# A change to a kernel

A Trainium2 kernel in raw Bass. Each change is traced through the code before it is run; then its result is given, and at the end why.

## The inputs

From the reference program:

~~~python
D_MODEL = 1024
BATCH = 1
SEQ = 512
DEPTH = 4
N_MIXERS = 3
N_A = (DEPTH + 2) // N_MIXERS
N_B = (DEPTH + 1) // N_MIXERS
N_C = DEPTH // N_MIXERS
DA_HEADS = 8
DA_HEAD_DIM = 64
DA_QK = 2 * DA_HEADS * DA_HEAD_DIM
DA_V = DA_HEADS * 2 * DA_HEAD_DIM
HG_EXPAND = 128
HG_HEADS = D_MODEL // HG_EXPAND
HG_KDIM = HG_EXPAND
HG_VDIM = D_MODEL // HG_HEADS
HG_FDIM = HG_HEADS * HG_KDIM
HG_CHUNK = 64
SW_Q_HEADS = 16
SW_KV_HEADS = 2
SW_HEAD_DIM = 64
SW_GROUP = SW_Q_HEADS // SW_KV_HEADS
SW_WINDOW = 128
SW_IN = SW_Q_HEADS * SW_HEAD_DIM + 2 * SW_KV_HEADS * SW_HEAD_DIM
N_BUCKETS = 32
MAX_DISTANCE = 128
N_BIAS_HEADS = 16
BLOCK = 128
D_FF = 4 * D_MODEL
PLE_DIM = 256
ALPHA = (2 * DEPTH) ** 0.25
BETA = (8 * DEPTH) ** -0.25
LN_EPS = 1e-5
RMS_EPS = 1e-6
DEPTH_2 = 1
CHUNK = 64
RET_HEADS = 4
RET_DK = 128
RET_DV = 256
RET_QK_WIDTH = RET_HEADS * RET_DK
RET_V_WIDTH = RET_HEADS * RET_DV
LRU_WIDTH = 1024
LRU_BLOCKS = 4
LRU_BLOCK = LRU_WIDTH // LRU_BLOCKS
LRU_CONV = 4
def setup_inputs(seed=0):
    out = dict(first_inputs(seed))
    for name, value in second_inputs(seed + 1).items():
        if name != "x":
            out[name + "_2"] = value
    return out
def setup_inputs(seed=0):
    import zlib
    import numpy as np
    out = dict(_drawn_inputs(seed))
    spreads = {}
    factors = {'hg_lower_bound': 8.0,
     'da_subln': 8.0,
     'hg_gnorm': 8.0,
     'sw_sinks': 8.0,
     'norm1_w_2': 3.611,
     'merge_gate_b_2': 8.0,
     'ret_gn_w_2': 22.941,
     'lru_conv_b_2': 9.074,
     'lru_b_r_2': 40.6,
     'lru_b_i_2': 27.887,
     'norm2_w_2': 12.755,
     'ffn_conv_b_2': 18.694,
     'norm_f_w_2': 8.097}
    for name, (base, spread) in spreads.items():
        noise = np.random.default_rng([zlib.crc32(name.encode()), seed]).standard_normal(out[name].shape)
        drawn = base * np.exp(spread * noise) if base else spread * noise
        out[name] = jnp.asarray(drawn.astype(out[name].dtype))
    for name, factor in factors.items():
        out[name] = (out[name] * factor).astype(out[name].dtype)
    return out
~~~

## The kernel

This version passes the check below. Parts that the changes do not touch are left out, as marked.

~~~python
import math
from contextlib import ExitStack
import numpy as np
import concourse.bass as bass
from concourse import mybir
F32 = mybir.dt.float32
F32R = mybir.dt.float32r
I32 = mybir.dt.int32
ALU = mybir.AluOpType
ACT = mybir.ActivationFunctionType
P = 128
S = 512
D = 1024
KT = D // P
# ... lines 15 to 27 left out
class Plan:
# ... lines 29 to 33 left out
        self.at = {}
    def stage(self, name, slabs, rels, order=None):
        s0, u0 = len(self.slabs), len(self.unit_rel)
        self.at[name] = (s0, u0)
# ... lines 38 to 44 left out
    def released(self, unit):
        e = self.unit_rel[unit]
        return e, sum(r == e for r in self.unit_rel[:unit + 1])
# ... lines 48 to 81 left out
PLAN = make_plan()
N_SLABS = len(PLAN.slabs)
X_GEN = {}
G_GEN = {}
# ... lines 86 to 93 left out
    at = 0
# ... lines 95 to 102 left out
class Own:
    def __init__(self, own):
        self.own, self.n, self.at, self.reg, self.per = own, {}, None, None, {}
    def sig(self, sem=None):
        sem = self.own if sem is None else sem
        self.n[sem.name] = self.n.get(sem.name, 0) + 1
        self.at = sem
        return sem, 1
    def others(self, sem, n):
        self.n[sem.name] = self.n.get(sem.name, 0) + n
    def value(self, sem):
        v = self.n.get(sem.name, 0)
        return v + self.reg * self.per.get(sem.name, 0) if self.reg is not None and self.per.get(sem.name, 0) else v
# ... lines 116 to 118 left out
        self.reg, self.per, self.n0, self.at = reg, {s.name: k for s, k in per.items()}, dict(self.n), None
# ... lines 120 to 124 left out
        self.reg, self.per, self.at = None, {}, None
def build(nc, stream, xin, pin, pos, vecs, relb, onehot, eye, swap, picks, decay, resets, out):
    with ExitStack() as ctx:
# ... lines 128 to 144 left out
        ones = place("ones", [P, P])
        swapm = place("swapm", [P, P])
# ... lines 147 to 150 left out
        arena = (top[0] + 31) // 32 * 32
        class Arena:
            def __init__(self, at=0):
                self.at = arena + at
            def __call__(self, name, shape, dt=F32):
                t = place(name, shape, dt, at=self.at)
                self.at += (int(np.prod(shape[1:])) * 4 + 31) // 32 * 32
                return t
        a = Arena()
        s1 = a("s1", [P, 2, S])
        s2 = a("s2", [P, 2, S])
        sq = a("sq", [P, 2, 2, S])
# ... lines 163 to 166 left out
        ln_end = a.at - arena
        a = Arena(ln_end)
        rl = a("rl", [P, 2, S])
        hid = a("hid", [P, 2, S])
        po = a("po", [P, KT, S])
# ... lines 172 to 175 left out
        a = Arena()
# ... lines 177 to 187 left out
        a = Arena()
# ... lines 189 to 199 left out
        hg_x = a("hg_x", [P, 4, P])
        hsq = a("hsq", [P, S])
        hrs = a("hrs", [P, S])
        hon = a("hon", [P, S])
        a = Arena()
        sw_k = a("sw_k", [P, 2, S])
        sw_v = a("sw_v", [P, 4, P])
        sw_q = a("sw_q", [P, 2, 2, S])
        sw_b = a("sw_b", [P, 2, 4, 256])
        sw_s = a("sw_s", [P, 2, 4, 256])
# ... lines 210 to 220 stand in the diff
        rt_o = a("rt_o", [P, 2, S])
# ... lines 222 to 232 stand in the diff
        lu = a("lu", [P, 2, S])
        li = a("li", [P, 2, S])
        a = Arena(ln_end)
        cv = a("cv", [P, 2, S])
        hid2 = a("hid2", [P, 2, S])
        fin = a("fin", [P, KT, S])
        a = Arena()
# ... lines 240 to 246 stand in the diff
        proj = ctx.enter_context(nc.psum_tensor("proj", [P, 4, S], F32))
        mix = ctx.enter_context(nc.psum_tensor("mix", [P, 4, S], F32))
        table = nc.dram_tensor("bias_table", [16, 1280], F32).ap()
        bias_da = nc.dram_tensor("bias_da", [16, P, S], F32).ap()
        bias_sw = nc.dram_tensor("bias_sw", [16, P, 256], F32).ap()
        def sem(name):
            return ctx.enter_context(nc.semaphore(name))
        raw_in = [sem("raw_in_even"), sem("raw_in_odd")]
        split_done = sem("split_done")
        pool_own = sem("pool_own")
        unit_done = sem("unit_done")
        rel = {"act": sem("banks_read_act"), "dve": sem("banks_read_dve")}
        xh_ready, xl_ready = sem("xh_ready"), sem("xl_ready")
        gh_ready, gl_ready = sem("gh_ready"), sem("gl_ready")
        act_own, dve_own = sem("act_own"), sem("dve_own")
        loaded = sem("loaded")
        table_out, biased = sem("table_out"), sem("biased")
        m = {}
        def M(name):
            if name not in m:
                m[name] = sem(name)
            return m[name]
        for name in ("start_pe start_act start_dve relu_done hid_done s1_done sq_done s2_done stats mean_read msq_read "
# ... lines 270 to 272 left out
                     "kdup kcopy rot_in rot_mm rot_done decay_in rsc rmul rav ro_copied rst rn_done sinks_done "
                     "bias_in0 bias_in1 sw_bias0 sw_bias1 hi_even hg_ln hg_f hg_fardiff hg_farexp hg_av sw_scores sw_masked sw_negmax sw_expd sw_attn "
                     "sw_transposed sw_at_copied sw_av sw_out sw_hi sw_lo pos_in trig z_ret r_mean rvar rstdd tap tap2 gelu2 stored "
# ... lines 276 to 278 left out
        def col(name, j=0, n=1):
            return vec[:, VEC[name] + j:VEC[name] + j + n]
        @block.sync
        def _(sp):
# ... lines 283 to 295 left out
            sp.wait_ge(M("stored"), KT * 16)
        @block.gpsimd
        def _(pool):
            def split(slot, raw_value, split_value, unit_value):
                pool.wait_ge(raw_in[slot], raw_value)
                if unit_value is not None:
                    pool.wait_ge(unit_done, unit_value)
                nc.gpsimd.tensor_tensor(whi[:, slot, 0], raw[:, slot, 0], one[:, 0:1].to_broadcast([P, 256]), ALU.mult).then_inc(pool_own, 1)
                nc.gpsimd.tensor_scalar(whi[:, slot, 1:], raw[:, slot, 1:], 1.0, 0.0, ALU.mult, ALU.add).then_inc(pool_own, 1)
# ... lines 305 to 307 left out
            def low_parts(l, gen):
                for k in range(KT):
                    pool.wait_ge(M("ln_full"), 8 * l + k + 1)
                    pool.wait_ge(*((xh_ready, 4 * gen + k // 2 + 1) if k % 2 else (M("ln_h"), 4 * l + k // 2 + 1)))
# ... lines 312 to 339 left out
        def _(pe):
# ... lines 341 to 345 left out
            def begin_unit(u, slab_value=None, rel_wait="static"):
                pe.wait_ge(split_done, PLAN.unit_slab[u] + 1 if slab_value is None else slab_value)
                if rel_wait == "static":
                    if u >= 2:
                        e, v = PLAN.released(u - 2)
                        pe.wait_ge(rel[e], v)
                elif rel_wait is not None:
                    pe.wait_ge(*rel_wait)
            def feature_chunk(u, k, kn, w0, operand):
                slot = PLAN.unit_slab[u] % 2
                oh, ol = operand
                for j in range(2):
                    c = slice(j * P, (j + 1) * P)
                    last = passes(proj[:, 2 * (u % 2) + j, :], (whi[:, slot, w0 + k, c], wlo[:, slot, w0 + k, c]),
                                  (oh[:, k, :], ol[:, k, :]), k == 0, k == kn - 1)
                return last
            def token_chunk(u, k, kn, operand, c0=0, width=256, banks=(0, 1)):
                slot = PLAN.unit_slab[u] % 2
                oh, ol = operand
                per = 4 // len(banks)
                for st in range(4):
                    o = proj[:, 2 * (u % 2) + banks[st // per], (st % per) * width:(st % per + 1) * width]
                    t = slice(st * P, (st + 1) * P)
                    w = slice(c0, c0 + width)
                    ah, al, wh, wl = oh[:, k, t], ol[:, k, t], whi[:, slot, k, w], wlo[:, slot, k, w]
                    nc.tensor.matmul(o, ah, wh, start=k == 0 and st % per == 0, stop=False, skip_group_check=True)
                    nc.tensor.matmul(o, ah, wl, start=False, stop=False, skip_group_check=True)
                    last = nc.tensor.matmul(o, al, wh, start=False, stop=k == kn - 1, skip_group_check=True)
                return last
            def operand_wait(which, gen, k):
                if k % 2 == 0:
                    hi, lo = (xh_ready, xl_ready) if which == "x" else (gh_ready, gl_ready)
                    pe.wait_ge(hi, gen * 4 + k // 2 + 1)
                    pe.wait_ge(lo, gen * 4 + k // 2 + 1)
            X, G = (xh, xl), (gh, gl)
            def whole_unit(u, which, gen=None, token=False, kn=8, w0=0, operand=None, **begin):
                begin_unit(u, **begin)
                op = operand or (X if which == "x" else G)
                for k in range(kn):
                    if gen is not None:
                        operand_wait(which, gen, k)
                    last = token_chunk(u, k, kn, op) if token else feature_chunk(u, k, kn, w0, op)
                last.then_inc(unit_done, 1)
            def out_chunks(layer, first, end):
                u = PLAN.at[f"out{layer}"][1]
                for k in range(first, end):
                    if k == 0:
                        begin_unit(u)
                    operand_wait("x", X_GEN[f"mix{layer}"], k)
                    last = feature_chunk(u, k, 8, 0, X)
                    if k == 7:
# ... lines 397 to 410 stand in the diff
                last = nc.tensor.matmul(mix[0:16, j, 0:320], rb[:, :], tab[:, j * 320:(j + 1) * 320], start=True, stop=True)
            last.then_inc(M("start_pe"), 1)
            pe.wait_ge(M("lamprod"), 1)
            pe.wait_ge(M("start_act"), 1)
            nc.tensor.matmul(mix[:, 0, 0:4], ones[0:64, :], small[0:64, 0:4], start=True, stop=True).then_inc(M("lamsum"), 1)
            pe.wait_ge(M("lamexp"), 1)
            def da_mixer(d, layer):
                s0, u0 = PLAN.at[f"mix{layer}"]
                gen = G_GEN[f"in{layer}"]
                def chunk(g, c):
                    u = u0 + 3 * g + c // 8
                    k = c % 8
                    if k == 0:
                        begin_unit(u)
                    if g == 0 and c < 8:
                        operand_wait("g", gen, k)
                    last = token_chunk(u, k, 8, G) if c // 8 == 2 else feature_chunk(u, k, 8, 0, G)
                    if k == 7:
                        last.then_inc(unit_done, 1)
                def scores(k):
                    it = 32 * d + k
                    g, hh, qb = k // 8, k // 4 % 2, k % 4
                    if k % 8 == 0:
                        e, v = PLAN.released(u0 + 3 * g + 1)
# ... lines 435 to 437 left out
                    for mp in range(2):
                        r = slice(64 * mp, 64 * mp + 64)
                        last = nc.tensor.matmul(mix[:, mp, 0:(qb + 1) * P], da_q[r, g % 2, hh, qb * P:(qb + 1) * P],
                                                da_k[r, g % 2, hh, 0:(qb + 1) * P], start=True, stop=True)
                    last.then_inc(M("scores"), 1)
                def transposes(k):
# ... lines 444 to 450 left out
                    for kb in range(qb + 1):
                        last = nc.tensor.transpose(mix[:, 2, kb * P:(kb + 1) * P], da_a[:, k % 2, kb * P:(kb + 1) * P], ident[:, :])
                    last.then_inc(M("transposed"), 1)
                def values(k):
                    it = 32 * d + k
                    g, hh, qb = k // 8, k // 4 % 2, k % 4
# ... lines 457 to 466 left out
                def mean_square(k):
# ... lines 468 to 470 left out
                    nc.tensor.matmul(mix[:, 2, :], ones[:, :], post_sq[:, :], start=True, stop=True).then_inc(M("o_ms"), 1)
# ... lines 472 to 487 left out
            def hg_mixer(layer):
                s0, u0 = PLAN.at[f"mix{layer}"]
                gen = G_GEN[f"in{layer}"]
                def chunk(g, c):
# ... lines 492 to 495 left out
                    if g == 0 and c < 8:
                        operand_wait("g", gen, k)
                    last = token_chunk(u, k, 8, G) if c // 8 == 2 else feature_chunk(u, k, 8, 0, G)
                    if k == 7:
                        last.then_inc(unit_done, 1)
                def level(hd, j):
                    g, hh = hd // 2, hd % 2
# ... lines 503 to 530 left out
                def values(hd):
                    g, hh = hd // 2, hd % 2
# ... lines 533 to 548 left out
                    nc.tensor.matmul(mix[:, 2, :], ones[:, :], hsq[:, :], start=True, stop=True).then_inc(M("o_ms"), 1)
# ... lines 550 to 565 left out
            def sw_mixer(layer):
                s0, u0 = PLAN.at[f"mix{layer}"]
                gen = G_GEN[f"in{layer}"]
                begin_unit(u0)
                for k in range(8):
                    operand_wait("g", gen, k)
# ... lines 572 to 574 left out
                last.then_inc(unit_done, 1)
                def chunk(g, c):
# ... lines 577 to 580 left out
                    if c == 7:
                        last.then_inc(unit_done, 1)
# ... lines 583 to 636 left out
            def ffn(layer):
# ... lines 638 to 640 left out
                for w in (u0 - 2, u0 - 1):
                    e, v = PLAN.released(w)
                    pe.wait_ge(rel[e], v)
                with pe.Fori(0, 4) as q:
                    for j in range(8):
                        u = u0 + j
                        begin_unit(u, slab_value=q * 8 + (s0 + j + 1), rel_wait=(rel["dve"], q * 8 + (base + j - 1)))
                        for k in range(8):
                            if j < 4:
                                operand_wait("x", xg, k)
                                last = feature_chunk(u, k, 8, 0, X)
                            else:
# ... lines 653 to 655 left out
                                last = feature_chunk(u, k, 8, 0, G)
                        last.then_inc(unit_done, 1)
            for layer in range(NL):
                if layer % 3 == 0:
                    da_mixer(layer // 3, layer)
                elif layer == 1:
# ... lines 662 to 666 left out
                for j in range(1, 4):
                    whole_unit(u0 + j, "x", X_GEN[f"mix{layer}"])
                stats(2 * layer)
                ffn(layer)
                s0, u0 = PLAN.at[f"ple{layer}"]
                pe.wait_ge(M("p_hi"), layer + 1)
                pe.wait_ge(M("p_lo"), layer + 1)
                for j in range(4):
                    whole_unit(u0 + j, "p", kn=2, w0=2 * j, operand=(ph, plo))
                    if j == 1:
                        stats(2 * layer + 1)
                s0, u0 = PLAN.at[f"gate{layer}"]
                for j in range(4):
                    whole_unit(u0 + j, "x", X_GEN[f"ln2{layer}"])
            stats(8, with_mean=False)
# ... lines 682 to 699 stand in the diff
                        for kb in range(4):
                            n = 4 * hd + kb
                            w = S - kb * P
                            if n >= 2:
# ... lines 704 to 728 stand in the diff
                u = u0 + j
                n = j // 2
                begin_unit(u)
                operand_wait("x", X_GEN["conv"], 2 * n)
                for k in range(2):
                    last = feature_chunk(u, k, 2, 2 * n, (xh[:, 2 * n:2 * n + 2, :], xl[:, 2 * n:2 * n + 2, :]))
                last.then_inc(unit_done, 1)
            for name, which, gen in (("ylru", "g", None), ("glru", "g", None), ("lruo", "x", X_GEN["lru"]),
                                     ("wout", "g", G_GEN["mixed"])):
                s0, u0 = PLAN.at[name]
                for j in range(4):
                    whole_unit(u0 + j, which, gen)
            stats(9, with_mean=False)
            s0, u0 = PLAN.at["ffnb"]
            base = PLAN.released(u0)[1] - 1
            for w in (u0 - 2, u0 - 1):
                e, v = PLAN.released(w)
                pe.wait_ge(rel[e], v)
            with pe.Fori(0, 3) as q:
                for j in range(12):
                    u = u0 + j
                    begin_unit(u, slab_value=q * 12 + (s0 + j + 1), rel_wait=(rel["dve"], q * 12 + (base + j - 1)))
                    for k in range(8):
                        if j < 8:
                            operand_wait("x", X_GEN["rms2"], k)
                            last = feature_chunk(u, k, 8, 0, X)
                        else:
# ... lines 756 to 758 left out
                            last = feature_chunk(u, k, 8, 0, G)
                    last.then_inc(unit_done, 1)
            stats(10, with_mean=False)
        @block.scalar
        def _(act):
            own = Own(act_own)
            A = nc.scalar.activation
            def mine():
                act.wait_ge(*own.last())
            def banks(u):
                return proj[:, 2 * (u % 2):2 * (u % 2) + 2, :]
            def done(u):
                act.wait_ge(unit_done, u + 1)
# ... lines 772 to 789 left out
            A(small[:, 44:52], col("lamb", 0, 8), ACT.Abs).then_inc(*own.sig())
            mine()
            A(small[:, 44:52], small[:, 44:52], ACT.Exp, scale=-1.0).then_inc(*own.sig(M("lamexp")))
            def ln_squares(u, j, l):
                act.wait_ge(rel["dve"], PLAN.released(u)[1])
                if j >= 2:
                    act.wait_ge(M("s2_done"), 3 * l + j - 1)
                A(sq[:, j % 2], h[:, 2 * j:2 * j + 2, :], ACT.Square).then_inc(*own.sig(M("sq_done")))
            def warm(func):
                A(small[:, 253:254], small[:, 252:253], func).then_inc(*own.sig())
            def ln_apply(l, i, which):
                act.wait_ge(M("stats"), 2 * l + 1)
# ... lines 802 to 813 left out
            def rms_apply(l, name, out_hi, hi_sem):
# ... lines 815 to 818 left out
                for k in range(8):
                    act.wait_ge(M("ln_u"), 8 * l + k + 1)
                    if out_hi is None:
                        A(fin[:, k, :], tln[:, k % 2, :], ACT.Copy, scale=col(name, k)).then_inc(*own.sig(M("final_out")))
                    else:
                        A(out_hi[:, k, :], tln[:, k % 2, :], ACT.Copy, scale=col(name, k)).then_inc(*own.sig(hi_sem if k % 2 else M("ln_h")))
# ... lines 825 to 829 left out
            def head_std(n, buf):
# ... lines 831 to 834 left out
                A(buf[:, :], mix[:, 2, :], ACT.Ln, scale=1.0 / P, bias=small[:, 252:253]).then_inc(*own.sig(M("o_std")))
                mine()
                A(buf[:, :], buf[:, :], ACT.Exp, scale=-0.5).then_inc(*own.sig(M("o_rstd")))
            def da_mixer(d, layer):
# ... lines 839 to 844 left out
                def evac(g, j):
# ... lines 846 to 850 left out
                    if j == 0:
                        ins = A(da_q[:, g % 2], banks(u), ACT.Copy, scale=0.125)
                    elif j == 1:
                        ins = A(da_k[:, g % 2], banks(u), ACT.Copy)
                    else:
                        ins = A(da_v[:, g % 2].rearrange("p (b s) n -> p b (s n)", b=2), banks(u), ACT.Copy)
                    ins.then_inc(*own.sig(rel["act"]))
# ... lines 858 to 909 left out
            def hg_mixer(layer):
                s0, u0 = PLAN.at[f"mix{layer}"]
                def evac(g, j):
# ... lines 913 to 918 left out
                    if j == 2:
                        ins = A(dst[:, g % 2].rearrange("p (b s) n -> p b (s n)", b=2), banks(u), ACT.Copy)
                    else:
                        ins = A(dst[:, g % 2], banks(u), ACT.Sigmoid if j == 0 else ACT.Silu)
                    ins.then_inc(*own.sig(rel["act"]))
# ... lines 924 to 972 left out
            def sw_mixer(layer):
# ... lines 974 to 979 left out
                def evac(g):
# ... lines 981 to 983 left out
                    A(sw_q[:, g % 2], banks(u0 + 1 + g), ACT.Copy, scale=0.125).then_inc(*own.sig(rel["act"]))
# ... lines 985 to 1010 left out
                kb = proj[:, 2 * (u0 % 2), :]
                for c in range(2):
                    r = slice(64 * c, 64 * c + 64)
                    A(sw_k[r, c, :], kb[r, :], ACT.Copy).then_inc(*own.sig(M("kcopy")))
# ... lines 1015 to 1031 left out
            def relu_unit(u, j, first, value):
                act.wait_ge(unit_done, value)
                A(rl[:, :, :], banks(u), ACT.Relu).then_inc(*own.sig(M("relu_done")))
            def ffn(layer):
# ... lines 1036 to 1038 left out
                def quarter(q):
                    for j in range(4):
                        act.wait_ge(unit_done, q * 8 + (u0 + j + 1) if q is not None else u0 + j + 25)
                        A(rl[:, :, :], banks(u0 + j), ACT.Relu).then_inc(*own.sig(M("relu_done")))
                        act.wait_ge(rel["dve"], q * 8 + (base + j + 1) if q is not None else base + j + 25)
# ... lines 1044 to 1049 left out
            for layer in range(NL):
                if layer % 3 == 0:
                    da_mixer(layer // 3, layer)
                elif layer == 1:
# ... lines 1054 to 1069 left out
                for j in range(4):
                    done(u0 + j)
                    A(po[:, 2 * j:2 * j + 2, :], banks(u0 + j), ACT.Copy).then_inc(*own.sig(rel["act"]))
                ln_apply(2 * layer + 1, layer, 1)
                s0, u0 = PLAN.at[f"gate{layer}"]
                for j in range(4):
                    done(u0 + j)
                    if layer * 4 + j >= 2:
                        act.wait_ge(M("h_new"), layer * 4 + j - 1)
                    A(sg[:, j % 2], banks(u0 + j), ACT.Sigmoid).then_inc(*own.sig(rel["act"]))
# ... lines 1080 to 1082 left out
                        A(gh[:, p2, :], h[:, p2, :], ACT.Copy).then_inc(*own.sig(gh_ready))
                    else:
                        if j >= 2:
                            act.wait_ge(M("s2_done"), 3 * 8 + j - 1)
                        A(sq[:, j % 2], h[:, p2, :], ACT.Square).then_inc(*own.sig(M("sq_done")))
            rms_apply(8, "norm1", gh, gh_ready)
            s0, u0 = PLAN.at["ret"]
            act.wait_ge(gl_ready, 4 * (G_GEN["in4"] + 1))
            act.dma_start(posi[:, :], pos).then_inc(M("pos_in"), 16)
            act.dma_start(rt_d[:, :, :], decay).then_inc(M("decay_in"), 16)
# ... lines 1093 to 1100 stand in the diff
                        n = 2 * g + j
# ... lines 1102 to 1113 stand in the diff
                    act.wait_ge(M("rav"), 4 * (hd + 1))
                    if hd:
# ... lines 1116 to 1121 stand in the diff
                    act.wait_ge(M("rvar"), hd + 1)
                    A(rt_rs[:, :], rt_rs[:, :], ACT.Sqrt).then_inc(*own.sig(M("rstdd")))
# ... lines 1124 to 1136 stand in the diff
                for t in range(2):
                    k = 2 * j + t
                    A(xc[:, k, :], banks(u0 + j)[:, t, :], ACT.Identity, scale=col("lconvw", 24 + k), bias=col("lconvb", k))\
                        .then_inc(*own.sig(M("tap")))
                act.wait_ge(rel["dve"], PLAN.released(u0 + j)[1])
                A(xh[:, 2 * j:2 * j + 2, :], xc[:, 2 * j:2 * j + 2, :], ACT.Copy).then_inc(*own.sig(xh_ready))
            s0, u0 = PLAN.at["lru"]
            for n in range(4):
                for s, (buf, b) in enumerate(((lr, "br"), (li, "bi"))):
                    done(u0 + 2 * n + s)
                    if n:
                        act.wait_ge(M("hl_done"), 2 * n)
                    for t in range(2):
                        A(buf[:, t, :], banks(u0 + 2 * n + s)[:, t, :], ACT.Sigmoid, bias=col(b, 2 * n + t))\
# ... lines 1151 to 1159 left out
            for j in range(4):
                done(u0 + j)
# ... lines 1162 to 1165 left out
                A(lr[:, :, :], banks(u0 + j), ACT.Gelu_apprx_tanh).then_inc(*own.sig(rel["act"]))
# ... lines 1167 to 1169 left out
            act.wait_ge(rel["dve"], PLAN.released(PLAN.at["reto"][1] + 3)[1])
            for j in range(4):
                done(u0 + j)
                for t in range(2):
                    k = 2 * j + t
                    A(sgt[:, k, :], banks(u0 + j)[:, t, :], ACT.Sigmoid, bias=col("mgb", 8 + k))\
# ... lines 1176 to 1185 left out
            def third(q):
                for j in range(4):
                    act.wait_ge(unit_done, q * 12 + (u0 + 2 * j + 1) if q is not None else u0 + 2 * j + 25)
                    act.wait_ge(gl_ready, q * 4 + (G_GEN["ffnb"] * 4 + j) if q is not None else G_GEN["ffnb"] * 4 + 8 + j)
                    for t in range(2):
# ... lines 1191 to 1193 left out
                        A(cv[:, t, :], banks(u0 + 2 * j)[:, t, :], ACT.Identity, scale=w, bias=b).then_inc(*own.sig(M("tap2")))
                    act.wait_ge(rel["dve"], q * 12 + (base + 2 * j + 1) if q is not None else base + 2 * j + 25)
                    A(cv[:, :, :], cv[:, :, :], ACT.Gelu_apprx_tanh).then_inc(*own.sig(M("gelu2")))
                    act.wait_ge(rel["dve"], q * 12 + (base + 2 * j + 2) if q is not None else base + 2 * j + 26)
# ... lines 1198 to 1207 left out
        def _(dve):
            own = Own(dve_own)
            V = nc.vector
            def mine():
                dve.wait_ge(*own.last())
            def banks(u):
                return proj[:, 2 * (u % 2):2 * (u % 2) + 2, :]
            def done(u):
                dve.wait_ge(unit_done, u + 1)
            def low_part(lo, full, hi, sem, hi_sem, hi_value):
                dve.wait_ge(hi_sem, hi_value)
                V.tensor_tensor(lo, full, hi.bitcast(F32), ALU.subtract).then_inc(*own.sig(sem))
            V.memset(ones[:, :], 1.0).then_inc(*own.sig())
# ... lines 1221 to 1246 left out
            for d in range(2):
                V.tensor_scalar(small[:, 8 + d:9 + d], small[:, 8 + d:9 + d], LAM_INIT[d], None, ALU.subtract).then_inc(*own.sig())
                V.tensor_scalar(small[:, 10 + d:11 + d], col("subln", d), 1.0 - LAM_INIT[d], None, ALU.mult).then_inc(*own.sig())
            dve.wait_ge(M("lamexp"), 2)
            ex = lambda j: small[:, 64 + 8 * j:72 + 8 * j]
            V.tensor_tensor(mxl, ex(0), ex(1), ALU.add).then_inc(*own.sig())
            for j in (2, 3):
                mine()
                V.tensor_tensor(mxl, mxl, ex(j), ALU.add).then_inc(*own.sig())
# ... lines 1256 to 1260 left out
            V.tensor_scalar(small[:, 20:28], small[:, 12:20], -1.0, 1.0, ALU.mult, ALU.add).then_inc(*own.sig())
            dve.wait_ge(M("lamexp"), 3)
            e_, s_, s2_, p_ = small[:, 44:52], small[:, 52:60], small[:, 160:168], small[:, 168:176]
            V.tensor_scalar(s_, e_, 2.0, None, ALU.add).then_inc(*own.sig())
# ... lines 1265 to 1272 left out
            for c in (13, 11, 9, 7, 5, 3):
                mine()
                V.scalar_tensor_tensor(p_, p_, 1.0 / c, s2_, ALU.add, ALU.mult).then_inc(*own.sig())
            mine()
            V.scalar_tensor_tensor(p_, p_, 1.0, s_, ALU.add, ALU.mult).then_inc(*own.sig())
            mine()
            V.tensor_scalar(e_, col("lamb", 0, 8), -8.0, 0.0, ALU.mult, ALU.max).then_inc(*own.sig())
            mine()
            V.scalar_tensor_tensor(small[:, 28:36], p_, 16.0, e_, ALU.mult, ALU.add).then_inc(*own.sig())
            mine()
            V.tensor_scalar(small[:, 36:44], small[:, 28:36], -1.0, None, ALU.mult).then_inc(*own.sig())
            def add_unit(u, j):
                done(u)
                mine()
# ... lines 1287 to 1301 stand in the diff
                dve.wait_ge(M("rstd_done"), l + 1)
                V.reciprocal(rstd[:, :], rstd[:, :]).then_inc(*own.sig())
            def ln_apply(l, gen):
                def centre(j):
                    p2 = slice(2 * j, 2 * j + 2)
                    mine()
                    V.tensor_tensor(h[:, p2, :], h[:, p2, :], mean[:, :].rearrange("p (a s) -> p a s", a=1).broadcast_to([P, 2, S]),
                                    ALU.subtract).then_inc(*own.sig())
                dve.wait_ge(M("mean_read"), 2 * l + 1)
                centre(0)
                dve.wait_ge(M("stats"), 2 * (l + 1))
# ... lines 1313 to 1315 left out
                V.tensor_scalar(rstd[:, :], rstd[:, :], 0.0, LN_EPS, ALU.max, ALU.add).then_inc(*own.sig(M("msq_read")))
# ... lines 1317 to 1320 left out
                for k in range(8):
                    if k >= 2:
                        dve.wait_ge(*((xh_ready, 4 * gen + (k - 2) // 2 + 1) if k % 2 else (M("ln_h"), 4 * l + (k - 2) // 2 + 1)))
# ... lines 1324 to 1326 left out
                    V.tensor_scalar(h[:, k, :], tln[:, k % 2, :], col("ln_g", c + k), col("ln_b", c + k), ALU.mult, ALU.add)\
# ... lines 1328 to 1330 left out
                dve.wait_ge(xl_ready, 4 * (gen + 1))
                own.others(xl_ready, 4)
            def scale_h(c=slice(0, KT)):
                mine()
                V.tensor_scalar(h[:, c, :], h[:, c, :], ALPHA, None, ALU.mult).then_inc(*own.sig())
            def rms_apply(l, name, out_hi, out_lo, lo_sem):
                dve.wait_ge(M("stats"), 16 + l - 8 + 1)
                V.tensor_scalar(rstd[:, :], mix[:, 1, :], 1.0 / D, None, ALU.mult).then_inc(*own.sig(M("msq_read")))
                rstd_from(l, RMS_EPS)
                gen = 4 * (G_GEN["in4"] if l == 8 else X_GEN["rms2"])
                def high(k):
                    if out_hi is None:
# ... lines 1343 to 1361 left out
            def da_mixer(d, layer):
# ... lines 1363 to 1386 left out
                def combine(k):
# ... lines 1388 to 1393 left out
                    V.scalar_tensor_tensor(da_a[:, k % 2, 0:w], da_s[:, k % 2, 0, 0:w], small[:, 176 + c:177 + c], da_t[:, k % 2, 0:w],
                                           ALU.mult, ALU.add).then_inc(*own.sig(M("attn")))
# ... lines 1396 to 1412 left out
            def hg_mixer(layer):
                s0, u0 = PLAN.at[f"mix{layer}"]
                def forget(g):
                    dve.wait_ge(rel["act"], PLAN.released(u0 + 4 * g)[1])
                    mine()
                    for t in range(2):
                        c = 2 * g + t
                        V.tensor_scalar(hg_f[:, g % 2, t, :], hg_f[:, g % 2, t, :], small[:, 20 + c:21 + c], small[:, 12 + c:13 + c], ALU.mult, ALU.add).then_inc(*own.sig(M("hg_f")))
                    mine()
                    for t in range(2):
                        V.tensor_scalar(hg_k[:, g % 2, t, :], hg_f[:, g % 2, t, :], -1.0, 1.0, ALU.mult, ALU.add).then_inc(*own.sig(M("hg_lf")))
                def scan(g):
                    dve.wait_ge(M("hg_ln"), g + 1)
                    mine()
                    for t in range(2):
                        V.tensor_tensor_scan(hg_f[:, g % 2, t, :], reset[:, :], hg_f[:, g % 2, t, :], 0.0, ALU.mult, ALU.add).then_inc(*own.sig(M("hg_ready")))
# ... lines 1429 to 1438 left out
                def product(hd, j):
# ... lines 1440 to 1442 left out
                    if j == 1:
                        dve.wait_ge(rel["act"], PLAN.released(u0 + 4 * (hd // 2) + 1)[1])
# ... lines 1445 to 1497 left out
                for k in range(81):
# ... lines 1499 to 1504 left out
                    if j == 0 and hd:
                        dve.wait_ge(rel["act"], PLAN.released(u0 + 4 * ((hd - 1) // 2) + 3)[1])
# ... lines 1507 to 1520 left out
            def sw_mixer(layer):
# ... lines 1522 to 1542 left out
                def normal(k):
# ... lines 1544 to 1549 left out
                    V.tensor_tensor(r, ss, es, ALU.add).then_inc(*own.sig())
# ... lines 1551 to 1569 left out
            def ffn(layer):
                s0, u0 = PLAN.at[f"ffn{layer}"]
                r0, g0 = 16 * layer, 4 * G_GEN[f"ffn{layer}"]
                def quarter(q, downs=True):
                    for j in range(4):
                        dve.wait_ge(M("relu_done"), q * 4 + (r0 + j + 1) if q is not None else r0 + 13 + j)
                        if own.at is not None:
                            mine()
                        V.scalar_tensor_tensor(hid[:, :, :], banks(u0 + j), 0.0, rl[:, :, :], ALU.max, ALU.mult).then_inc(*own.sig(rel["dve"]))
                        dve.wait_ge(gh_ready, q * 4 + (g0 + j + 1) if q is not None else g0 + 13 + j)
                        V.tensor_tensor(gl[:, 2 * j:2 * j + 2, :], hid[:, :, :], gh[:, 2 * j:2 * j + 2, :].bitcast(F32), ALU.subtract)\
                            .then_inc(*own.sig(gl_ready))
                    for j in range(4):
                        p2 = slice(2 * j, 2 * j + 2)
                        dve.wait_ge(unit_done, q * 8 + (u0 + 4 + j + 1) if q is not None else u0 + 29 + j)
                        mine()
                        V.tensor_tensor(h[:, p2, :], h[:, p2, :], banks(u0 + 4 + j), ALU.add).then_inc(*own.sig(rel["dve"]))
# ... lines 1587 to 1595 left out
            for layer in range(NL):
# ... lines 1597 to 1613 left out
                for j in range(4):
                    p2 = slice(2 * j, 2 * j + 2)
                    dve.wait_ge(rel["act"], PLAN.released(u0 + j)[1])
# ... lines 1617 to 1619 left out
                    V.tensor_tensor(h[:, p2, :], h[:, p2, :], sg[:, j % 2], ALU.add).then_inc(*own.sig(M("h_new")))
# ... lines 1621 to 1629 left out
            V.tensor_scalar(ang[:, :], ang[:, :], col("invf"), None, ALU.mult).then_inc(*own.sig())
# ... lines 1631 to 1634 left out
            for dst, quarter_turn in ((sinf, 0.0), (cosf, 0.25)):
                mine()
                V.tensor_scalar(turn[:, :], ang[:, :], 1.0 / (2 * math.pi), quarter_turn, ALU.mult, ALU.add).then_inc(*own.sig())
                mine()
                V.tensor_scalar(turn[:, :], turn[:, :], MAGIC, None, ALU.add).then_inc(*own.sig())
# ... lines 1640 to 1642 left out
                for c in (C1, C2, C3):
                    mine()
                    V.scalar_tensor_tensor(dst[:, :], turn[:, :], -c, src[:, :], ALU.mult, ALU.add).then_inc(*own.sig())
                    src = dst
                mine()
                V.tensor_scalar(dst[:, :], dst[:, :], quarter_turn * 2 * math.pi, 3.1415925, ALU.add, ALU.min).then_inc(*own.sig())
# ... lines 1649 to 1651 left out
            for g in range(2):
                for j in range(2):
# ... lines 1654 to 1656 left out
                    dve.wait_ge(rel["act"], PLAN.released(u0 + 6 * g + j)[1])
                    dst = rt_q if j == 0 else rt_k
                    for hh in range(2):
                        mine()
                        V.tensor_tensor(rt_t[:, 0, :], rt_f[:, hh, :], cosf[:, :], ALU.mult).then_inc(*own.sig())
                        dve.wait_ge(M("rot_mm"), n + 1)
                        V.tensor_tensor(rt_t[:, 1, :], mix[:, hh, :], sinf[:, :], ALU.mult).then_inc(*own.sig())
                        mine()
                        V.tensor_tensor(dst[:, hh, :], rt_t[:, 0, :], rt_t[:, 1, :], ALU.add).then_inc(*own.sig(M("rot_done")))
                for hh in range(2):
# ... lines 1667 to 1680 left out
                    V.tensor_scalar(rt_rs[:, :], rt_rs[:, :], 0.0, RMS_EPS, ALU.max, ALU.add).then_inc(*own.sig(M("rvar")))
# ... lines 1682 to 1688 left out
                    dve.wait_ge(rel["act"], PLAN.released(u0 + 6 * g + 4 + hh)[1])
                    for t in range(2):
                        mine()
                        V.scalar_tensor_tensor(rt_o[:, t, :], rt_o[:, t, :], col("gnw", 2 * hd + t), rt_g[:, hh, t, :], ALU.mult, ALU.mult)\
                            .then_inc(*own.sig(M("z_ret") if t else None))
                    low_part(xl[:, 2 * hd:2 * hd + 2, :], rt_o[:, :, :], xh[:, 2 * hd:2 * hd + 2, :], xl_ready, xh_ready, 4 * X_GEN["ret"] + hd + 1)
            s0, u0 = PLAN.at["reto"]
            for j in range(4):
                dve.wait_ge(rel["act"], PLAN.released(PLAN.at["gret"][1] + j)[1])
                done(u0 + j)
                V.tensor_tensor(mixt[:, 2 * j:2 * j + 2, :], sgt[:, 2 * j:2 * j + 2, :], banks(u0 + j), ALU.mult).then_inc(*own.sig(rel["dve"]))
# ... lines 1700 to 1711 left out
            for n in range(4):
                p2 = slice(2 * n, 2 * n + 2)
                dve.wait_ge(rel["act"], PLAN.released(u0 + 2 * n + 1)[1])
# ... lines 1715 to 1720 left out
                V.scalar_tensor_tensor(lu[:, :, :], li[:, :, :], 1.0, lu[:, :, :], ALU.add, ALU.mult).then_inc(*own.sig(M("b_done")))
# ... lines 1722 to 1724 left out
                for t in range(2):
                    V.tensor_tensor_scan(xc[:, 2 * n + t, :], la[:, t, :], xc[:, 2 * n + t, :], 0.0, ALU.mult, ALU.add).then_inc(*own.sig(M("hl_done")))
            s0, u0 = PLAN.at["ylru"]
            for j in range(4):
                p2 = slice(2 * j, 2 * j + 2)
                dve.wait_ge(rel["act"], PLAN.released(u0 + j)[1])
# ... lines 1731 to 1734 left out
            for j in range(4):
                p2 = slice(2 * j, 2 * j + 2)
                dve.wait_ge(rel["act"], PLAN.released(PLAN.at["glru"][1] + j)[1])
                done(u0 + j)
                V.tensor_tensor(sgt[:, p2, :], sgt[:, p2, :], banks(u0 + j), ALU.mult).then_inc(*own.sig(rel["dve"]))
                mine()
                V.tensor_tensor(mixt[:, p2, :], mixt[:, p2, :], sgt[:, p2, :], ALU.add).then_inc(*own.sig(M("mixed")))
# ... lines 1742 to 1821 left out
    def put(name, a, at=0):
# ... lines 1823 to 1875 left out
~~~

## The check

Each version is built for the chip and then run in the instruction-level simulator with its race detector on. The run must end, and the outputs must be finite and agree with the reference within bounds. A version can fail by a data race, a semaphore race, a deadlock, NaN or inf, wrong values, a read of memory that it has not written, or a refusal by the build. The simulator fills memory that was never written with NaN and refuses most reads of bytes that still belong to an earlier tile.

## Change 1, to the kernel above

~~~diff
--- before.py
+++ after.py
@@ -210,11 +210,11 @@
         sw_at = a("sw_at", [P, 2, 4, P])
         sw_o = a("sw_o", [P, 2, 2, P])
         a = Arena()
-        rt_f = a("rt_f", [P, 2, S])
         rt_t = a("rt_t", [P, 2, S])
         rt_q = a("rt_q", [P, 2, S])
         rt_k = a("rt_k", [P, 2, S])
         rt_v = a("rt_v", [P, 2, 4, 256])
+        rt_g_at = a.at - arena
         rt_g = a("rt_g", [P, 2, 2, S])
         rt_d = a("rt_d", [P, 4, S])
         rt_s = a("rt_s", [P, 2, S])
@@ -222,11 +222,13 @@
         rt_o2 = a("rt_o2", [P, 2, S])
         rt_m = a("rt_m", [P, S])
         rt_rs = a("rt_rs", [P, S])
+        rt_end = a.at - arena
+        rt_f = a("rt_f", [P, 2, S])
         cosf = a("cosf", [P, S])
         sinf = a("sinf", [P, S])
+        sgt = Arena(rt_end)("sgt", [P, KT, S])
         a = Arena()
         mixt = a("mixt", [P, KT, S])
-        sgt = a("sgt", [P, KT, S])
         xc = a("xc", [P, KT, S])
         lr = a("lr", [P, 2, S])
         la = a("la", [P, 2, S])
@@ -240,7 +242,7 @@
         tab = a("tab", [33, 1280])
         rb = a("rb", [33, 16])
         tabo = a("tabo", [16, 1280])
-        a = Arena(ln_end)
+        a = Arena(rt_g_at)
         posi = a("posi", [P, S], I32)
         ang = a("ang", [P, S])
         turn = a("turn", [P, S])
@@ -397,14 +399,10 @@
                         last.then_inc(unit_done, 1)
             def stats(l, with_mean=True):
                 if with_mean:
-                    pe.wait_ge(M("s1_done"), 3 * (l + 1) if l < 8 else 0)
-                    for j in range(2):
-                        last = nc.tensor.matmul(mix[:, 0, :], ones[:, :], s1[:, j, :], start=j == 0, stop=j == 1)
-                    last.then_inc(M("stats"), 1)
+                    pe.wait_ge(M("s1_done"), l + 1)
+                    nc.tensor.matmul(mix[:, 0, :], ones[:, :], s1[:, 0, :], start=True, stop=True).then_inc(M("stats"), 1)
                 pe.wait_ge(M("s2_done"), 3 * (l + 1))
-                for j in range(2):
-                    last = nc.tensor.matmul(mix[:, 1, :], ones[:, :], s2[:, j, :], start=j == 0, stop=j == 1)
-                last.then_inc(M("stats"), 1)
+                nc.tensor.matmul(mix[:, 1, :], ones[:, :], s2[:, 0, :], start=True, stop=True).then_inc(M("stats"), 1)
             pe.wait_ge(loaded, 16 * LOADS)
             pe.wait_ge(M("start_dve"), 1)
             for j in range(4):
@@ -682,18 +680,33 @@
             def ret_mixer():
                 s0, u0 = PLAN.at["ret"]
                 gen = G_GEN["in4"]
+                def chunks(u, first, end):
+                    for c in range(first, end):
+                        v, k = u + c // 8, c % 8
+                        if k == 0:
+                            begin_unit(v)
+                        if v == u0:
+                            operand_wait("g", gen, k)
+                        last = token_chunk(v, k, 8, G) if v - u0 in (2, 3, 8, 9) else feature_chunk(v, k, 8, 0, G)
+                        if k == 7:
+                            last.then_inc(unit_done, 1)
+                def rotate(g, j):
+                    n = 2 * g + j
+                    e, v = PLAN.released(u0 + 6 * g + j)
+                    pe.wait_ge(rel[e], v)
+                    if n:
+                        pe.wait_ge(M("rot_done"), 2 * n)
+                    for hh in range(2):
+                        last = nc.tensor.matmul(mix[:, hh, :], swapm[:, :], rt_f[:, hh, :], start=True, stop=True)
+                    last.then_inc(M("rot_mm"), 1)
                 for g in range(2):
-                    for j in range(6):
-                        whole_unit(u0 + 6 * g + j, "g", gen if g == 0 else None, token=j in (2, 3))
-                        if j < 2:
-                            n = 2 * g + j
-                            e, v = PLAN.released(u0 + 6 * g + j)
-                            pe.wait_ge(rel[e], v)
-                            if n:
-                                pe.wait_ge(M("rot_done"), 2 * n)
-                            for hh in range(2):
-                                last = nc.tensor.matmul(mix[:, hh, :], swapm[:, :], rt_f[:, hh, :], start=True, stop=True)
-                            last.then_inc(M("rot_mm"), 1)
+                    u = u0 + 6 * g
+                    chunks(u, 0, 10)
+                    rotate(g, 0)
+                    chunks(u, 10, 18)
+                    rotate(g, 1)
+                    chunks(u, 18, 32)
+                    fill, share = 32, (1, 1, 1, 1, 2, 2) if g == 0 else (2, 2, 2, 2, 4, 4)
                     for hh in range(2):
                         hd = 2 * g + hh
                         pe.wait_ge(M("rot_done"), 2 * (2 * g + 2))
@@ -704,25 +717,33 @@
                                 pe.wait_ge(M("rmul"), n - 1)
                             nc.tensor.matmul(mix[:, n % 2, 0:w], rt_k[:, hh, kb * P:(kb + 1) * P], rt_q[:, hh, kb * P:S],
                                              start=True, stop=True).then_inc(M("rsc"), 1)
+                            chunks(u, fill, fill + share[kb])
+                            fill += share[kb]
                             if kb == 0:
                                 e, v = PLAN.released(u0 + 6 * g + 3)
                                 pe.wait_ge(rel[e], v)
+                                if hd:
+                                    pe.wait_ge(M("ro_copied"), 2 * hd)
                             pe.wait_ge(M("rmul"), n + 1)
                             for t in range(2):
                                 last = nc.tensor.matmul(mix[:, 2 + t, kb * P:S], rt_v[:, hh, kb, t * P:(t + 1) * P],
                                                         rt_s[:, n % 2, 0:w], start=kb == 0, stop=kb == 3)
                             last.then_inc(M("rav"), 1)
+                        chunks(u, fill, fill + share[4])
+                        fill += share[4]
                         pe.wait_ge(M("ro_copied"), 2 * hd + 2)
                         for src, b in ((rt_o, 0), (rt_o2, 1)):
                             for t in range(2):
                                 last = nc.tensor.matmul(mix[:, b, :], ones[:, :], src[:, t, :], start=t == 0, stop=t == 1)
                         last.then_inc(M("rst"), 1)
+                        chunks(u, fill, fill + share[5])
+                        fill += share[5]
                         pe.wait_ge(M("rn_done"), hd + 1)
                         pe.wait_ge(M("r_mean"), 2 * (hd + 1))
             ret_mixer()
             for name, which, gen in (("gret", "g", None), ("reto", "x", X_GEN["ret"]), ("xlru", "g", None)):
                 s0, u0 = PLAN.at[name]
-                for j in range(4):
+                for j in range(2 if name == "gret" else 0, 4):
                     whole_unit(u0 + j, which, gen)
             s0, u0 = PLAN.at["lru"]
             for j in range(8):
@@ -1093,8 +1114,14 @@
             act.wait_ge(M("rot_in"), 1)
             A(sinf[:, :], sinf[:, :], ACT.Sin).then_inc(*own.sig(M("trig")))
             A(cosf[:, :], cosf[:, :], ACT.Sin).then_inc(*own.sig(M("trig")))
+            def ret_gate(j):
+                u = PLAN.at["gret"][1] + j
+                done(u)
+                for t in range(2):
+                    k = 2 * j + t
+                    A(sgt[:, k, :], banks(u)[:, t, :], ACT.Sigmoid, bias=col("mgb", k)).then_inc(*own.sig(rel["act"] if t else None))
             for g in range(2):
-                for j in range(6):
+                for j in range(4):
                     u = u0 + 6 * g + j
                     done(u)
                     if j < 2:
@@ -1102,12 +1129,8 @@
                         if n:
                             act.wait_ge(M("rot_done"), 2 * n)
                         ins = A(rt_f[:, :, :], banks(u), ACT.Copy, scale=1.0 if j == 0 else P ** -0.5)
-                    elif j < 4:
+                    else:
                         ins = A(rt_v[:, j - 2].rearrange("p (b s) n -> p b (s n)", b=2), banks(u), ACT.Copy)
-                    else:
-                        if g:
-                            act.wait_ge(M("z_ret"), 2)
-                        ins = A(rt_g[:, j - 4], banks(u), ACT.Silu)
                     ins.then_inc(*own.sig(rel["act"]))
                 for hh in range(2):
                     hd = 2 * g + hh
@@ -1116,6 +1139,14 @@
                         act.wait_ge(xl_ready, 4 * X_GEN["ret"] + hd)
                     A(rt_o[:, :, :], mix[:, 2:4, :], ACT.Copy).then_inc(*own.sig(M("ro_copied")))
                     A(rt_o2[:, :, :], mix[:, 2:4, :], ACT.Square).then_inc(*own.sig(M("ro_copied")))
+                    for j in ((hh,) if g == 0 else (0, 1) if hh == 0 else ()):
+                        done(u0 + 6 * g + 4 + j)
+                        if g and j == 0:
+                            act.wait_ge(M("z_ret"), 2)
+                        A(rt_g[:, j], banks(u0 + 6 * g + 4 + j), ACT.Silu).then_inc(*own.sig(rel["act"]))
+                    if hd == 3:
+                        ret_gate(0)
+                        ret_gate(1)
                     act.wait_ge(M("rst"), hd + 1)
                     A(rt_m[:, :], mix[:, 0, :], ACT.Copy, scale=1.0 / 256).then_inc(*own.sig(M("r_mean")))
                     A(rt_rs[:, :], mix[:, 0, :], ACT.Square, scale=1.0 / 256).then_inc(*own.sig(M("r_mean")))
@@ -1124,13 +1155,8 @@
                     act.wait_ge(M("z_ret"), hd + 1)
                     A(xh[:, 2 * hd:2 * hd + 2, :], rt_o[:, :, :], ACT.Copy).then_inc(*own.sig(xh_ready))
             act.wait_ge(xl_ready, 4 * (X_GEN["ret"] + 1))
-            s0, u0 = PLAN.at["gret"]
-            for j in range(4):
-                done(u0 + j)
-                for t in range(2):
-                    k = 2 * j + t
-                    A(sgt[:, k, :], banks(u0 + j)[:, t, :], ACT.Sigmoid, bias=col("mgb", k))\
-                        .then_inc(*own.sig(rel["act"] if t else None))
+            ret_gate(2)
+            ret_gate(3)
             s0, u0 = PLAN.at["xlru"]
             for j in range(4):
                 done(u0 + j)
@@ -1287,15 +1313,22 @@
                 p2 = slice(2 * j, 2 * j + 2)
                 V.tensor_tensor(h[:, p2, :], h[:, p2, :], banks(u), ALU.add).then_inc(*own.sig(rel["dve"]))
             def sums(j, l, with_mean=True):
+                def add(total, pair, sem=None):
+                    if j < 3:
+                        mine()
+                        V.tensor_tensor(total[:, :, :], pair[0], pair[1], ALU.add).then_inc(*own.sig(None if j < 3 and sem is M("s1_done") else sem))
+                        if j == 2:
+                            mine()
+                            V.tensor_tensor(total[:, 0, :], total[:, 0, :], total[:, 1, :], ALU.add).then_inc(*own.sig())
+                    else:
+                        for t in range(2):
+                            mine()
+                            V.tensor_tensor(total[:, 0, :], total[:, 0, :], pair[1][:, t, :], ALU.add).then_inc(*own.sig(sem if t else None))
                 if with_mean and j:
-                    mine()
-                    a0 = h[:, 0:2, :] if j == 1 else s1[:, :, :]
-                    V.tensor_tensor(s1[:, :, :], a0, h[:, 2 * j:2 * j + 2, :], ALU.add).then_inc(*own.sig(M("s1_done")))
+                    add(s1, (h[:, 0:2, :] if j == 1 else s1[:, :, :], h[:, 2 * j:2 * j + 2, :]), M("s1_done"))
                 if j:
                     dve.wait_ge(M("sq_done"), 4 * l + j + 1)
-                    mine()
-                    a0 = sq[:, 0] if j == 1 else s2[:, :, :]
-                    V.tensor_tensor(s2[:, :, :], a0, sq[:, j % 2], ALU.add).then_inc(*own.sig(M("s2_done")))
+                    add(s2, (sq[:, 0] if j == 1 else s2[:, :, :], sq[:, j % 2]), M("s2_done"))
             def rstd_from(l, eps):
                 mine()
                 V.tensor_scalar(rstd[:, :], rstd[:, :], 0.0, eps, ALU.max, ALU.add).then_inc(*own.sig(M("msq_read")))
~~~

### Trace

1. The hunks in order.
   - Layout: `rt_f` moves from the front of the retention arena to after `rt_rs`. `sgt` moves from behind `mixt` to `rt_end`. `posi/ang/turn` move from `ln_end` to `rt_g_at`.
   - PE `stats`: one matmul per statistic on `s1[:,0]`, `s2[:,0]`; the `s1_done` wait becomes `l + 1`.
   - PE `ret_mixer`: `whole_unit` calls become `chunks` interleaved with `rotate` and the heads. Two `gret` units move inside, a `ro_copied` wait is added, and the later `gret` loop starts at 2.
   - ACT: `rt_g` evacuations and `ret_gate(0)`, `ret_gate(1)` move into the head loop.
   - DVE `sums`: folds the two halves, with new signal counts.

2. Offsets, bytes per partition from the arena start: `rt_t` 0, `rt_q` 4096, `rt_k` 8192, `rt_v` 12288, `rt_g` 20480, `rt_d` 28672, `rt_s` 36864, `rt_o` 40960, `rt_o2` 45056, `rt_m` 49152, `rt_rs` 51200. So `rt_end` = 53248, then `rt_f` 53248, `cosf` 57344, `sinf` 59392, end 61440. `sgt` is 53248..69632. In the other arena `mixt` is 0, `xc` 16384, `lr` 32768, `la` 36864, `lu` 40960, `li` 45056, end 49152, below `sgt`. The old ends were 61440 and 65536, so the top of this pair grows by 4 KiB. The DA and HG arenas and the resident tiles are partly left out, so no total can be formed.

3. Does `ret_gate` overwrite live data? `k` 0 and 1 cover 53248..57344, which is `rt_f`; `k` 2 and 3 cover `cosf` and `sinf`. ACT writes them at `hd == 3` after `act.wait_ge(M("rav"), 4 * (hd + 1))` = 16. PE raises those only after `pe.wait_ge(M("rot_done"), 2 * (2 * g + 2))` = 8. The eighth `rot_done` is DVE's last rotation add, issued after `mine()` on the product with `sinf`; the PE reads of `rt_f` precede `rot_mm`, which DVE awaited. `k` 4..7 lie above `sinf`. Closed by the `rav` wait.

4. `posi/ang/turn` occupy 20480..26624, inside `rt_g` and possibly inside the LayerNorm tiles (the sizes of some of those are left out). The DMA follows `act.wait_ge(gl_ready, 4 * (G_GEN["in4"] + 1))`, by which the whole norm that feeds `gl` has finished; the exact low-part code is left out. `rt_d` at 28672 does not touch `turn`. `rt_g` is first written at `hd` 0, and ACT passed `rot_in` and both `Sin` calls before that, so DVE is finished with `turn`. Ordered.

5. `xc` now covers parts of `rt_v`, `rt_g` and `rt_d`; `mixt` now covers `rt_t`, `rt_q`, `rt_k` and the first half of `rt_v`. ACT writes `xc` after `xl_ready` reaches `4 * (X_GEN["ret"] + 1)`, which follows the final DVE read of `rt_g`, and PE's `rv` products came before `rav`. DVE writes `mixt` after `done(u0 + j)` of `reto`, and PE is past all head matmuls by then. Later, `xc` shares bytes with the norm tiles, as the old `sgt` did; the norm of `wout` comes after `ylru` has consumed it. No overlap in time shows.

6. Counts in `sums`. `s1`: j=1 and j=2 sign `own`; j=3 signs `own` for t=0 and `s1_done` for t=1. That is one per `l`, and `stats` waits `l + 1`, `l` being 0..7 with a mean. `s2`: j=1 gives one, j=2 gives one on its first add, j=3 gives one at t=1, so three per `l` against `3 * (l + 1)`. ACT's `3 * l + j - 1` at j=2 needs the j=1 add, which read `sq[:,0]` before it is rewritten; at j=3 it needs the j=2 add. Both hold.

7. Values: j=1 is chunks 0,1 plus 2,3; j=2 adds 4,5 and folds half 1 into half 0; j=3 adds chunk 6 then 7. All eight are in `s1[:,0]`. Each add is preceded by `mine()`, which closes the DVE read-after-write that the Trainium skill's VectorE page says the pipeline drain does not make safe. `s2_done` at j=2 rises before the fold, but PE waits for the third. Operands are fp32 SBUF slices of [P, S], legal for DVE. Other waiters on `s1_done`, if any, are in left-out lines.

8. PE for g=0. `chunks(u, 0, 10)` runs unit 0 and two chunks of unit 1; `rotate(0,0)` waits for unit 0's release. `chunks(u, 10, 18)` finishes unit 1 and begins unit 2 after unit 0's release. `rotate(0,1)` waits `rot_done` 2 and unit 1's release, which ACT gives after `rot_done` 2. `chunks(u, 18, 32)` finishes units 2 and 3. Per head the shares sum to 8: unit 4 in head 0, unit 5 in head 1, total 48 chunks.

9. Could head 0 lock? ACT: `rav` 4, two `ro_copied`, then `done(u0+4)`. PE after `rav`: two chunks, wait `ro_copied` 2, `rst` matmuls, the last two chunks, which finish unit 4. ACT therefore proceeds, signs `rel`, then takes `rst`. PE's next waits, `rn_done` from DVE and `r_mean` from ACT, follow. DVE's wait on unit 4's release is met before `z_ret`. No cycle.

10. g=1: unit 6 begins on release of unit 4 and unit 7 on unit 5, both signed in heads 0 and 1. Shares sum to 16 per head. Head 2 runs unit 10 in the kb loop and unit 11 in the last two shares. ACT takes 10 then 11 after `z_ret` 2, so both `rt_g` halves are free. Head 3 runs units 12 and 13, needing releases 10 and 11, both from head 2. `done` of 13 is met after the `rst` matmuls, before PE waits `r_mean` 8. No cycle.

11. Is `u0 + 12` `gret`'s first unit? The stages are listed as `ret`, `gret`, `reto`; the plan lines are left out, but the old PE order `ret` then `gret` fits consecutive numbering. ACT releases run 0..5, 6..9, 10, 11, 12, 13, then 14, 15: unit order, as `released` counts. The token set `(2, 3, 8, 9)` is the old j in (2, 3).

12. PSUM: the interleaved chunks write `proj`, the head matmuls write `mix`; different banks, so an open `rav` group in `mix` 2,3 is not cleared by a chunk's start. `ro_copied >= 2 * hd` repeats an earlier wait. `mix` 0,1 for `rotate` in g=1 come after `r_mean` 4.

13. Weighing: the riskiest new access is `sgt` over `rt_f`, `cosf` and `sinf`, closed by `rav` 16 behind `rot_done` 8. The remaining risk is unseen: total space and left-out waiters. A pass is the forecast.

Verdict before the run: it passes the check (chance of passing: 85 in 100).

### Result

The version passed the check.

## Why change 1 passed

A near version failed with a data race:

~~~text
RaceCondition: Single-core race (core 0)
WRITE(ang_140) without proper synchronization with prior op WRITE(rt_d_117) that updates decay_in to 16, but this WRITE only waited on decay_in >= 0. The prior op is SDMA packets on HWDGE queue of Activation (qActDynamicHW) engines 0,1,2,3,4,5,6,7,8,9,10,11,12,13,14,15 (#38 on engine 0).
Prior Instruction I-15222 : ACT DMACopy out=[dt.float32@rt_d_117_set:[[2048, 128], [1, 2048]]] in=[dt.float32@in_decay_set:[[2048, 128], [1, 2048]]] queue=qActDynamicHW mode=Copy oob_is_err=True cce_op=AluOpType.bypass single_packet=False ant_dge_precooked=True  update:S[decay_in]+=16
[cut]
~~~

From that version to this one:

~~~diff
--- before.py
+++ after.py
@@ -215,4 +215,5 @@
         rt_k = a("rt_k", [P, 2, S])
         rt_v = a("rt_v", [P, 2, 4, 256])
+        rt_g_at = a.at - arena
         rt_g = a("rt_g", [P, 2, 2, S])
         rt_d = a("rt_d", [P, 4, S])
@@ -242,5 +243,5 @@
         rb = a("rb", [33, 16])
         tabo = a("tabo", [16, 1280])
-        a = Arena(ln_end)
+        a = Arena(rt_g_at)
         posi = a("posi", [P, S], I32)
         ang = a("ang", [P, S])
~~~

The easiest break is the scratch for the angles. Moving `rt_f` from the front pulls `rt_d` down 4096 bytes, to 28672..36864 from the arena start. ACT issues `act.dma_start(posi[:, :], pos)` and then `act.dma_start(rt_d[:, :, :], decay)`, while DVE writes `ang`. `rt_g_at = a.at - arena` with `a = Arena(rt_g_at)` puts `posi`, `ang` and `turn` at 20480..26624, inside `rt_g`, so no order against `decay_in` is needed.

The near version kept `a = Arena(ln_end)`. Its message names `WRITE(ang_140)` against the `rt_d_117` DMA, with only `decay_in >= 0` waited for. Those two lines are the whole difference. For `ang` to reach `rt_d`, `ln_end` must be above 24576; the tiles that fix it are partly left out. In the kernel before the change the same scratch was safe with `rt_d` at 32768, so disjoint bytes, not a wait, likely protected it.

The reuse of `rt_g` holds because ACT first writes it in head 0, after `act.wait_ge(M("rot_in"), 1)` and the `Sin` calls. The rule comes from the message: a write over a DMA's bytes needs proper synchronization with that DMA, such as a wait for its semaphore.

The trace in hindsight. The forecast was right. Step 4 decided it: `posi/ang/turn` at 20480..26624 and `rt_d` from 28672, recounted and correct, which is the separation that the near version lacked. Step 4 did not note that staying at `ln_end` would have collided.

Step 4 rested on left-out lines for the norm's low parts and for where `rot_in` is raised, step 11 on the left-out plan, and step 5 on left-out reads of `xc`. The result settles for the simulator the open space total, the unit numbering and any unseen waiter on `s1_done`. The chip was not run.

To carry over. When a tile is moved out of an overlaid arena, recompute the byte ranges of all tiles that shift with it, and check each DMA destination among them against scratch placed by a separate base such as `ln_end`.
